# A change to a kernel

A Trainium2 kernel in raw Bass. Each change is traced through the code before it is run; then its result is given, and at the end why.

## The inputs

From the reference program:

~~~python
D_MODEL = 1024
BATCH = 1
SEQ = 512
DEPTH = 1
D_RNN = 1280
N_RNN_BLOCKS = 10
RNN_BLOCK = D_RNN // N_RNN_BLOCKS
RNN_CONV_WIDTH = 4
LRU_C = 8.0
N_HEADS = 8
HEAD_DIM = 128
D_ATTN = N_HEADS * HEAD_DIM
Q_BLOCK = 128
D_FF = 3 * D_MODEL
FFN_CONV_WIDTH = 3
RMS_EPS = 1e-6
SPLIT_SIZES = (D_RNN, D_RNN, D_ATTN, D_ATTN, D_ATTN, N_HEADS, 2 * D_MODEL)
D_IN = sum(SPLIT_SIZES)
N_MOD = 6
kernel_name = "hybrid_rglru_fox_convffn_adaln"
_drawn_inputs = setup_inputs
def setup_inputs(seed: int = 0) -> dict:
    key = jax.random.key(seed)
    ks = iter(jax.random.split(key, 40))
    nrm = lambda shape, s: jax.random.normal(next(ks), shape, jnp.float32) * s
    L = DEPTH
    a0 = jax.random.uniform(next(ks), (L, D_RNN), jnp.float32, 0.9, 0.999)
    return {
        "x": nrm((BATCH, SEQ, D_MODEL), 1.0),
        "c": nrm((BATCH, D_MODEL), 1.0),
        "w_ada": nrm((L, D_MODEL, N_MOD * D_MODEL), D_MODEL ** -0.5),
        "b_ada": nrm((L, N_MOD * D_MODEL), 0.01),
        "g_norm1": 1.0 + nrm((L, D_MODEL), 0.02),
        "w_in": nrm((L, D_MODEL, D_IN), D_MODEL ** -0.5),
        "w_rnn_conv": nrm((L, RNN_CONV_WIDTH, D_RNN), RNN_CONV_WIDTH ** -0.5),
        "b_rnn_conv": nrm((L, D_RNN), 0.01),
        "w_lru_a": nrm((L, N_RNN_BLOCKS, RNN_BLOCK, RNN_BLOCK), RNN_BLOCK ** -0.5),
        "b_lru_a": nrm((L, D_RNN), 0.01),
        "w_lru_i": nrm((L, N_RNN_BLOCKS, RNN_BLOCK, RNN_BLOCK), RNN_BLOCK ** -0.5),
        "b_lru_i": nrm((L, D_RNN), 0.01),
        "lru_lambda": jnp.log(a0) - jnp.log1p(-a0),
        "b_fgate": 3.0 + nrm((L, N_HEADS), 0.1),
        "w_proj_rnn": nrm((L, D_RNN, D_MODEL), D_RNN ** -0.5),
        "w_proj_attn": nrm((L, D_ATTN, D_MODEL), D_ATTN ** -0.5),
        "w_out": nrm((L, D_MODEL, D_MODEL), D_MODEL ** -0.5),
        "g_norm2": 1.0 + nrm((L, D_MODEL), 0.02),
        "w_ffn_up": nrm((L, D_MODEL, 2 * D_FF), D_MODEL ** -0.5),
        "w_ffn_conv": nrm((L, FFN_CONV_WIDTH, D_FF), FFN_CONV_WIDTH ** -0.5),
        "b_ffn_conv": nrm((L, D_FF), 0.01),
        "w_ffn_down": nrm((L, D_FF, D_MODEL), D_FF ** -0.5),
        "w_ada_final": nrm((D_MODEL, 2 * D_MODEL), D_MODEL ** -0.5),
        "b_ada_final": nrm((2 * D_MODEL,), 0.01),
        "g_final": 1.0 + nrm((D_MODEL,), 0.02),
    }
def setup_inputs(seed=0):
    import zlib
    import numpy as np
    out = dict(_drawn_inputs(seed))
    spreads = {}
    factors = {'b_ada': 3.691,
     'g_norm1': 5.088,
     'b_rnn_conv': 8.0,
     'b_lru_a': 35.389,
     'b_lru_i': 31.582,
     'b_fgate': 64.0,
     'g_norm2': 4.952,
     'b_ffn_conv': 37.322,
     'b_ada_final': 5.46,
     'g_final': 9.714}
    for name, (base, spread) in spreads.items():
        noise = np.random.default_rng([zlib.crc32(name.encode()), seed]).standard_normal(out[name].shape)
        drawn = base * np.exp(spread * noise) if base else spread * noise
        out[name] = __import__('jax').numpy.asarray(drawn.astype(out[name].dtype))
    for name, factor in factors.items():
        out[name] = (out[name] * factor).astype(out[name].dtype)
    return out
~~~

## The kernel

This version passes the check below. Parts that the changes do not touch are left out, as marked.

~~~python
import concourse.bass as bass
from concourse import mybir
from contextlib import ExitStack
FP32 = mybir.dt.float32
F32R = mybir.dt.float32r
BF16 = mybir.dt.bfloat16
ACT = mybir.ActivationFunctionType
ALU = mybir.AluOpType
AX_X = mybir.AxisListType.X
ds = bass.ds
P = 128
T = 512
NB = T // P
D = 1024
KD = D // P
DR = 1280
NR = DR // P
# ... lines 18 to 23 left out
RING = 2
# ... lines 25 to 31 left out
C_RNN = 0
C_MIX = C_RNN + NR
C_ATT = C_MIX + 2 * KD
# ... lines 35 to 52 left out
def hybrid_block(nc, x, c, w_ada, b_ada, g_norm1, w_in, w_rnn_conv, b_rnn_conv, w_lru_a, b_lru_a,
# ... lines 54 to 57 left out
    with ctx:
# ... lines 59 to 65 left out
        HI, LO = 0, 1
        h = at("h", 0, [P, 2, KD, T], F32R)
        wsplit = at("wsplit", 32, [P, RING, 2, 2048], F32R)
        wraw = at("wraw", 64, [P, RING, 2048])
# ... lines 70 to 95 left out
        diag1 = at("diag1", 184, [P, T])
        cact_rows = at("cact_rows", 188, [P, KD, P])
        merged_a = at("merged_a", 144, [P, KD, T])
# ... lines 99 to 120 left out
        ident = at("ident", 200, [P, P])
        ones = at("ones", 200.5, [P, P])
# ... lines 123 to 147 left out
        ps = ctx.enter_context(nc.psum_tensor("ps", [P, 8, T], FP32))
# ... lines 149 to 166 left out
        w_loaded = [sem(f"w_loaded{s}") for s in range(RING)]
# ... lines 168 to 177 left out
        w_hi = sem("w_hi")
        w_lo = sem("w_lo")
        w_used = sem("w_used")
# ... lines 181 to 211 left out
        fl_step = sem("fl_step")
# ... lines 213 to 232 left out
        sigr_done = sem("sigr_done")
        mixa_done = sem("mixa_done")
# ... lines 235 to 286 left out
        def landed(c0, i=0, stride=2):
            return 16 * (c0 // 2 + 1) + 8 * stride * i
        def whole(c0, i=0, stride=2):
            return c0 + RING + 1 + stride * i
        def first(c0, i=0, stride=2):
# ... lines 292 to 295 left out
        S_AT = [(2, 0), (4, 0), (2, P), (3, 0)]
# ... lines 297 to 300 left out
        PT_AT = {0: (5, 0, 0), 1: (6, 0, 4 * P), 3: (6, 3 * P, 7 * P), 2: (4, 2 * P, 8 * P)}
# ... lines 302 to 305 left out
        def _(sp):
            def load(c0, i, src, k, n, stride=2):
                s = c0 % 2
                sp.wait_ge(w_lo, c0 + 1 + stride * i)
                sp.dma_start(wraw[:, s, 0:k * n].rearrange("p (k n) -> p k n", k=k), src)\
# ... lines 311 to 340 left out
            with sp.Fori(1, NR // 2) as i:
# ... lines 342 to 345 left out
            load(C_MIX, 0, cols_of(w_in_v, COL_MR, P), KD, P)
            load(C_MIX + 1, 0, cols_of(w_in_v, COL_MR + P, P), KD, P)
            with sp.Fori(0, KD - 2) as j:
                load(C_MIX + 2, j, cols_of(w_pr_v, P * j, P), NR, P)
                load(C_MIX + 3, j, cols_of(w_in_v, COL_MR + 2 * P + P * j, P), KD, P)
                load_ada(4 + j, cols_of(w_ada_v, 4 * T + T * j, T))
            load(C_MIX + 14, 0, cols_of(w_pr_v, 6 * P, P), NR, P)
            load(C_MIX + 15, 0, cols_of(w_pr_v, 7 * P, P), NR, P)
# ... lines 354 to 360 left out
            sp.wait_ge(fl_step, 6)
# ... lines 362 to 364 left out
            with sp.Fori(4, 2 * H - 3, 4) as i4:
# ... lines 366 to 383 left out
            for idx in range(10, 12):
                load_up(idx - 9)
                load_ada(idx, cols_of(w_ada_v, T * idx, T))
            with sp.Fori(3, 7) as i:
                load_up(i)
                load_ada(9 + i, cols_of(w_adf_v, T * i - 3 * T, T))
            with sp.Fori(7, NF // 2) as i:
                load_up(i)
            with sp.Fori(0, NF // 4) as i:
                rows_of = w_dn_v[:, ds(4 * i, 4), :]
                load(C_DOWN, i, rows_of[:, 0:2], 2, D)
                load(C_DOWN + 1, i, rows_of[:, 2:4], 2, D)
            for b in range(NB):
                for half in range(2):
                    if b == NB - 1 and half == 1:
                        sp.wait_ge(o_last, 1)
                    else:
                        sp.wait_ge(o_add, 2 * b + half + 1)
                    cs = slice(T * half, T * half + T)
                    sp.dma_start(out_v[:, b, cs], o_nat[:, b, cs]).then_inc(out_stored, 16)
            sp.wait_ge(out_stored, 16 * 2 * NB)
        @block.gpsimd
        def _(pool):
            pool.memset(ident[:, :], 0.0).then_inc(consts, 1)
            pool.memset(maskb[:, :], 0.0).then_inc(consts, 1)
            pool.wait_ge(consts, 2)
            pool.affine_select(out=ident[:, :], in_=ident[:, :], compare_op=ALU.not_equal, fill=1.0,
                               base=0, pattern=[[-1, P]], channel_multiplier=1).then_inc(consts, 1)
            pool.affine_select(out=maskb[:, :], in_=maskb[:, :], compare_op=ALU.is_ge, fill=MASKED,
                               base=0, pattern=[[-1, P]], channel_multiplier=1).then_inc(consts, 1)
            pool.wait_ge(consts, 4)
            pool.tensor_copy(identb[:, :], ident[:, :]).then_inc(consts, 1)
            pool.memset(ones[:, :], 1.0).then_inc(consts, 1)
# ... lines 417 to 428 stand in the diff
                for t in range(2):
                    pool.wait_ge(sig_done, 4 * i + t + 1)
                    pool.wait_ge(conv_tap, 6 * i + 3 * t + 3)
                    pool.tensor_tensor(ig[:, t], ig[:, t], xc[:, t], ALU.mult).then_inc(ix_done, 1)
                for t in range(2):
# ... lines 434 to 439 stand in the diff
                    cs = slice(T * half, T * half + T)
                    pool.wait_ge(o_mul, 2 * b + half + 1)
                    pool.tensor_tensor(o_nat[:, b, cs], o_nat[:, b, cs], bc[:, 1, cs], ALU.add).then_inc(o_add, 1)
            for b in range(NB - 1):
                pool.wait_ge(x2_mul, 2 * b + 2)
                pool.tensor_tensor(x2[:, b, T:D], x2[:, b, T:D], x1_nat[:, b, T:D], ALU.add).then_inc(x2_add1, 1)
                if b:
                    shift(b - 1)
            shift(NB - 2)
            shift(NB - 1)
        @block.scalar
        def _(ae):
            def hi(c0, i=0, n=2048, stride=2):
                s = c0 % 2
                ae.wait_ge(w_loaded[s], landed(c0, i, stride))
                ae.wait_ge(w_used, c0 + 1 + stride * i)
                ae.activation(wsplit[:, s, HI, 0:n], wraw[:, s, 0:n], ACT.Copy).then_inc(w_hi, 1)
            def rows(a, r0, src, n):
                ae.dma_start(vrows[r0:r0 + n, a], src).then_inc(vec_loaded if a else vec_a_loaded, 16)
            def as_rows(v):
                return v.rearrange("(r p) -> r p", p=P)
            rows(0, V_BADA, as_rows(b_ada[0])[0:5 * KD], 5 * KD)
            rows(0, V_G1, as_rows(g_norm1[0]), KD)
            rows(0, V_CW, w_rnn_conv[0].rearrange("t (r p) -> (t r) p", p=P), 4 * NR)
            ae.wait_ge(c_loaded, 16)
            ae.activation(csig, ccol, ACT.Sigmoid).then_inc(csig_done, 1)
            rows(1, V_CB - V_ROWS_A, as_rows(b_rnn_conv[0]), NR)
            rows(1, V_BA - V_ROWS_A, as_rows(b_lru_a[0]), NR)
            rows(1, V_BI - V_ROWS_A, as_rows(b_lru_i[0]), NR)
            rows(1, V_LAM - V_ROWS_A, as_rows(lru_lambda[0]), NR)
            rows(1, V_G2 - V_ROWS_A, as_rows(g_norm2[0]), KD)
            rows(2, V_FW - V_ROWS_B, w_ffn_conv[0].rearrange("t (r p) -> (t r) p", p=P), 3 * NF)
            rows(2, V_FB - V_ROWS_B, as_rows(b_ffn_conv[0]), NF)
# ... lines 473 to 486 left out
            ae.activation(fws[:, HI].rearrange("p k h -> p (k h)"),
# ... lines 488 to 492 left out
            for k in range(KD):
                ae.wait_ge(h_tmp, k + 1)
                ae.activation(h[:, HI, k], htmp[:, k % 2], ACT.Identity,
                              bias=mod[:, M_SH1 + k:M_SH1 + k + 1]).then_inc(h_hi, 1)
            def conv_first(i, t):
# ... lines 498 to 501 left out
                else:
                    ae.wait_ge(w_used, whole(C_RNN, i))
# ... lines 504 to 506 left out
            def lru_high(i):
                ae.wait_ge(lru_loaded, 32 + 32 * i)
                wait_from(ae, gate_mm, 4 * i)
                ae.activation(lru_w[:, HI].rearrange("p a n d -> p (a n d)"),
                              lru_raw[:, :].rearrange("p a n d -> p (a n d)"), ACT.Copy)\
                  .then_inc(lru_hi, 1)
            def gates_first(i):
# ... lines 514 to 522 left out
                for t in range(2):
                    if t == 0:
                        ae.wait_ge(tile0, first(C_RNN + 1, i))
                    else:
                        ae.wait_ge(w_used, whole(C_RNN + 1, i))
# ... lines 528 to 554 left out
            with ae.Fori(1, NR // 2) as i:
                rnn_step(i)
            def branch_gate(j, c0, i=0):
                ae.wait_ge(w_used, whole(c0, i))
                ae.activation(merged_a[:, j], ps[:, 0 if c0 != C_MIX + 1 else 1, :], ACT.Sigmoid)\
                  .then_inc(sigr_done, 1)
            i = NR // 2 - 1
            hi(C_MIX + 1, 0, KD * P)
            gates_first(i)
            gates_exp(i, (0,))
            hi(C_MIX + 2, 0, NR * P)
# ... lines 566 to 568 left out
            branch_gate(0, C_MIX)
            branch_gate(1, C_MIX + 1)
            with ae.Fori(0, KD - 2) as j:
                hi(C_MIX + 3, j, KD * P)
                hi(C_MIX + 4, j, NR * P)
                branch_gate(j + 2, C_MIX + 3, j)
            hi(C_MIX + 15, 0, NR * P)
            ae.wait_ge(fl_step, 2)
            ae.activation(fl2[:, :], fl2[:, :], ACT.Exp).then_inc(fl_act, 1)
            ae.wait_ge(fl_step, 3)
            ae.activation(fl2[:, :], fl2[:, :], ACT.Ln).then_inc(fl_act, 1)
            hi(C_ATT)
            def qk_hi(i, t, which):
# ... lines 582 to 584 left out
                else:
                    ae.wait_ge(w_used, whole(c0, i, 4))
                ae.activation(qk[:, t, which, HI], ps[:, t, :], ACT.Copy,
                              scale=SCALE if which == 0 else 1.0).then_inc(att_hi, 1)
            def v_hi(i, half):
                if half == 0:
                    ae.wait_ge(tile0, first(C_ATT + 2, i, 4))
                else:
                    ae.wait_ge(w_used, whole(C_ATT + 2, i, 4))
                ae.activation(vh[:, HI, 2 * half:2 * half + 2].rearrange("p b d -> p (b d)"),
                              ps[:, half, :], ACT.Copy).then_inc(att_hi, 1)
            def gate_a(i, t):
                if t == 0:
                    ae.wait_ge(tile0, first(C_ATT - 1, i, 4))
                else:
                    ae.wait_ge(w_used, whole(C_ATT - 1, i, 4))
# ... lines 601 to 607 left out
            def probs_hi(i, t):
                for g, (bank, a, n, to) in enumerate(PT_EVAC):
                    ae.wait_ge(t_mm, 6 * (i - 1) + 3 * t + g + 1)
                    ae.activation(pt[:, HI, to:to + n], ps[:, bank, a:a + n], ACT.Copy).then_inc(pt_hi, 1)
            def y_hi(i, t):
                ae.wait_ge(pv_mm, 2 * (i - 1) + t + 1)
                ae.activation(yatt[:, HI, 2 * (i - 1) + t], ps[:, 7, :], ACT.Copy).then_inc(ya_hi, 1)
# ... lines 615 to 642 left out
            with ae.Fori(1, H // 2) as i:
# ... lines 644 to 655 left out
            for cc in range(4):
                if cc:
                    hi(C_PRA + 1 + cc)
                for t in range(2):
                    jt = 2 * cc + t
                    ae.wait_ge(mb_add, jt + 1)
                    ae.activation(h[:, HI, jt], mt[:, t], ACT.Copy).then_inc(mb_hi, 1)
# ... lines 663 to 679 left out
            for k in range(KD):
                ae.wait_ge(h2_tmp, k + 1)
                ae.activation(h[:, HI, k], htmp2[:, k % 2], ACT.Identity,
# ... lines 683 to 690 left out
            def down_hi(c0, i=0):
                hi(c0, i)
                for u in range(2):
                    n = 2 * (c0 - C_DOWN) + u
                    ae.wait_ge(act_done, n + 1 + 4 * i)
                    ae.activation(act_s[:, 2 * (c0 % 2) + u, HI], act[:, n + 4 * i], ACT.Copy)\
                      .then_inc(act_hi, 1)
            def up_step(i, following, weights=True):
                if weights:
                    hi(C_UP + 1, i)
                for t in range(2):
                    if t == 0:
                        ae.wait_ge(tile0, first(C_UP, i))
                    else:
                        ae.wait_ge(w_used, whole(C_UP, i))
# ... lines 706 to 715 left out
            with ae.Fori(1, NF // 2 - 1) as i:
                up_step(i, lambda i: hi(C_UP + 2, i))
            up_step(NF // 2 - 1, lambda i: down_hi(C_DOWN))
            with ae.Fori(0, NF // 4 - 1) as i:
# ... lines 720 to 736 left out
        def _(ve):
            F = FP32
            def lo(c0, i=0, n=2048, stride=2):
                s = c0 % 2
                ve.wait_ge(w_hi, c0 + 1 + stride * i)
                ve.tensor_tensor(wsplit[:, s, LO, 0:n], wraw[:, s, 0:n],
                                 wsplit[:, s, HI, 0:n].bitcast(F), ALU.subtract).then_inc(w_lo, 1)
            def ada(idx):
# ... lines 745 to 764 left out
                if not first_ones:
                    ve.wait_ge(ada_part, 8 * (idx - 3) + 8)
                    ve.tensor_copy(ada_split[:, HI], ada_acc[:, :]).then_inc(ada_hl, 1)
                    ve.wait_ge(ada_hl, 2 * (idx - N_START) + 1)
                    ve.tensor_tensor(ada_split[:, LO], ada_acc[:, :], ada_split[:, HI].bitcast(F), ALU.subtract)\
                      .then_inc(ada_hl, 1)
            def ada_store(idx, bank=6):
                ve.wait_ge(ada_mm, idx + 1)
                ve.tensor_tensor(ada_diag[:, :].rearrange("p (j n) -> p j n", j=4),
                                 ps[:, bank, :].rearrange("p (j n) -> p j n", j=4),
                                 ident[:, :].rearrange("p (a n) -> p a n", a=1).broadcast_to([P, 4, P]),
# ... lines 776 to 796 left out
            ve.sem_inc(w_lo, RING)
# ... lines 798 to 803 left out
            for k in range(KD):
                ve.tensor_scalar(cact_rows[:, k], ones[:, :], cact[:, k:k + 1], None, ALU.mult)\
# ... lines 806 to 816 left out
            for b in range(NB):
                ve.tensor_scalar(diag1[:, P * b:P * b + P], ident[:, :], rs1[:, b:b + 1], None, ALU.mult)\
# ... lines 819 to 828 left out
            ve.tensor_tensor(fws[:, LO].rearrange("p k h -> p (k h)"), fw[:, :, :].rearrange("p k h -> p (k h)"),
                             fws[:, HI].rearrange("p k h -> p (k h)").bitcast(F), ALU.subtract).then_inc(fw_lo, 1)
# ... lines 831 to 837 left out
            def h_low(k):
                ve.wait_ge(h_hi, k + 1)
                ve.scalar_tensor_tensor(h[:, LO, k], htmp[:, k % 2], mod[:, M_SH1 + k:M_SH1 + k + 1],
                                        h[:, HI, k].bitcast(F), ALU.add, ALU.subtract).then_inc(h_lo, 1)
# ... lines 842 to 856 left out
            def xr_split(i, t):
                wait_from(ve, gate_mm, 4 * i)
                ve.wait_ge(conv_tap, 6 * i + 3 * t + 3)
                ve.tensor_copy(xrs[:, t, HI], xc[:, t]).then_inc(xr_part, 1)
                ve.wait_ge(xr_part, 4 * i + 2 * t + 1)
                ve.tensor_tensor(xrs[:, t, LO], xc[:, t], xrs[:, t, HI].bitcast(F), ALU.subtract)\
                  .then_inc(xr_part, 1)
            def lru_low(i):
                ve.wait_ge(lru_hi, 1 + i)
                ve.tensor_tensor(lru_w[:, LO].rearrange("p a n d -> p (a n d)"),
                                 lru_raw[:, :].rearrange("p a n d -> p (a n d)"),
                                 lru_w[:, HI].rearrange("p a n d -> p (a n d)").bitcast(F), ALU.subtract)\
# ... lines 869 to 888 left out
            def y_split(i, t):
                ve.wait_ge(y_done, 2 * i + t + 1)
                ve.tensor_copy(yrnn[:, HI, 2 * i + t], gl[:, t]).then_inc(y_part, 1)
                ve.wait_ge(y_part, 4 * i + 2 * t + 1)
                ve.tensor_tensor(yrnn[:, LO, 2 * i + t], gl[:, t], yrnn[:, HI, 2 * i + t].bitcast(F),
                                 ALU.subtract).then_inc(y_part, 1)
            def rnn_step(i, inner=True):
                if inner:
                    lo(C_RNN + 1, i)
# ... lines 898 to 901 left out
                    decay(i - 1)
                conv(i, 1)
                xr_split(i, 1)
                lo(C_RNN + 2, i)
                if inner:
                    recur(i - 1, 0)
                    recur(i - 1, 1)
                    y_split(i - 1, 0)
                    y_split(i - 1, 1)
            ve.wait_ge(w_lo, RING + 2)
            rnn_step(0, inner=False)
            n = 1
            def lam_do(ins):
                nonlocal n
                ins.then_inc(lam_step, 1)
                n += 1
                ve.wait_ge(lam_step, n)
            ve.wait_ge(lam_exp, 1)
            lam_do(ve.tensor_scalar(lam_t, lam_e, 2.0, None, ALU.add))
            lam_do(ve.reciprocal(lam_t, lam_t))
            lam_do(ve.tensor_tensor(lam_t, lam_t, lam_e, ALU.mult))
            lam_do(ve.tensor_tensor(lam_u, lam_t, lam_t, ALU.mult))
            lam_do(ve.tensor_scalar(lam_p, lam_u, 2.0 / 17, 2.0 / 15, ALU.mult, ALU.add))
            for d in (13, 11, 9, 7, 5, 3, 1):
                lam_do(ve.tensor_tensor(lam_p, lam_p, lam_u, ALU.mult))
                lam_do(ve.tensor_scalar(lam_p, lam_p, 2.0 / d, None, ALU.add))
            lam_do(ve.tensor_tensor(lam_p, lam_p, lam_t, ALU.mult))
            lam_do(ve.tensor_scalar(lam_u, lam, -1.0, 0.0, ALU.mult, ALU.max))
            lam_do(ve.tensor_tensor(lam_p, lam_p, lam_u, ALU.add))
            lam_do(ve.tensor_scalar(sp_m8, lam_p, -LRU_C, None, ALU.mult))
            lam_do(ve.tensor_scalar(sp_p4, lam_p, LRU_C / 2, None, ALU.mult))
            assert n == LAM_STEPS
            ve.wait_ge(xT_stored, 16)
# ... lines 935 to 945 stand in the diff
            lo(C_MIX + 2, 0, NR * P)
            decay(i, (1,))
            recur(i, 0)
# ... lines 949 to 961 stand in the diff
            ve.tensor_scalar(fl1[:, :], ps[0:H, 3, :], bfg[:, 0:1], None, ALU.add).then_inc(fl_step, 1)
            ve.wait_ge(fl_step, 1)
            ve.scalar_tensor_tensor(fl2[:, :], fl1[:, :], -1.0, fl1[:, :], ALU.mult, ALU.min).then_inc(fl_step, 1)
            ve.wait_ge(fl_act, 1)
            ve.tensor_scalar(fl2[:, :], fl2[:, :], 1.0, None, ALU.add).then_inc(fl_step, 1)
            ve.tensor_scalar(fl1[:, :], fl1[:, :], 0.0, None, ALU.min).then_inc(fl_step, 1)
            ve.wait_ge(fl_act, 2)
            ve.wait_ge(fl_step, 4)
            ve.tensor_tensor(fl1[:, :], fl2[:, :], fl1[:, :], ALU.subtract).then_inc(fl_step, 1)
# ... lines 971 to 977 stand in the diff
            ve.tensor_copy(nFq[:, :, :].rearrange("p b h -> p (b h)"), ps[:, 3, 0:NB * H]).then_inc(fl_step, 1)
            ve.wait_ge(fl_step, 7)
            def qk_lo(i, t, which):
                n0 = 1 + 2 * which + t
                ve.wait_ge(att_hi, n0 + 6 * i)
                ve.scalar_tensor_tensor(qk[:, t, which, LO], ps[:, t, :], SCALE if which == 0 else 1.0,
                                        qk[:, t, which, HI].bitcast(F), ALU.mult, ALU.subtract)\
                  .then_inc(att_lo, 1)
            def v_lo(i, half):
                ve.wait_ge(att_hi, 5 + half + 6 * i)
                sl = slice(2 * half, 2 * half + 2)
                ve.tensor_tensor(vh[:, LO, sl].rearrange("p b d -> p (b d)"), ps[:, half, :],
                                 vh[:, HI, sl].rearrange("p b d -> p (b d)").bitcast(F), ALU.subtract)\
                  .then_inc(att_lo, 1)
            def scores_add(i, t):
                if t == 0:
                    ve.wait_ge(nF_loaded, 16 * i)
                for turn, qb in enumerate(S_ORDER):
                    n = P * (qb + 1)
                    bank, a = S_AT[qb]
                    pr = prob[:, t, P_AT[qb]:P_AT[qb] + n]
                    ve.wait_ge(s_mm, 8 * (i - 1) + 4 * t + S_READY[turn])
                    ve.scalar_tensor_tensor(pr, ps[:, bank, a:a + n], nFq[:, qb, ds(2 * (i - 1) + t, 1)],
                                            nFb[:, t, 0:n], ALU.subtract, ALU.add).then_inc(s_add, 1)
                    ve.wait_ge(s_add, 8 * (i - 1) + 4 * t + turn + 1)
                    ve.tensor_reduce(nmx[:, t, qb:qb + 1], pr, AX_X, ALU.max, negate=True).then_inc(s_max, 1)
            def probs_norm(i, t):
                ve.wait_ge(p_exp, 8 * (i - 1) + 4 * t + 4)
                ve.reciprocal(rsum[:, t], psum_row[:, t]).then_inc(p_rec, 1)
                ve.wait_ge(p_rec, 2 * (i - 1) + t + 1)
                for qb in range(NB):
                    pr = prob[:, t, P_AT[qb]:P_AT[qb] + P * (qb + 1)]
                    ve.tensor_scalar(pr, pr, rsum[:, t, qb:qb + 1], None, ALU.mult).then_inc(p_norm, 1)
            def probs_lo(i, t):
                for g, (bank, a, n, to) in enumerate(PT_EVAC):
                    ve.wait_ge(pt_hi, 6 * (i - 1) + 3 * t + g + 1)
                    ve.tensor_tensor(pt[:, LO, to:to + n], ps[:, bank, a:a + n],
                                     pt[:, HI, to:to + n].bitcast(F), ALU.subtract).then_inc(pt_lo, 1)
            def y_lo(i, t):
                ve.wait_ge(ya_hi, 2 * (i - 1) + t + 1)
                ve.tensor_tensor(yatt[:, LO, 2 * (i - 1) + t], ps[:, 7, :],
                                 yatt[:, HI, 2 * (i - 1) + t].bitcast(F), ALU.subtract).then_inc(ya_lo, 1)
            def att_step(i):
                scores_add(i, 0)
                lo(C_ATT, i, stride=4)
# ... lines 1023 to 1026 left out
                lo(C_ATT + 1, i, stride=4)
# ... lines 1028 to 1031 left out
                lo(C_ATT + 2, i, stride=4)
# ... lines 1033 to 1035 left out
                lo(C_ATT + 3, i, stride=4)
                v_lo(i, 0)
                v_lo(i, 1)
            lo(C_ATT + 1)
            qk_lo(0, 0, 0)
            qk_lo(0, 1, 0)
            lo(C_ATT + 2)
            qk_lo(0, 0, 1)
            qk_lo(0, 1, 1)
            lo(C_ATT + 3)
            v_lo(0, 0)
            v_lo(0, 1)
            with ve.Fori(1, H // 2) as i:
# ... lines 1049 to 1051 left out
            lo(C_PRA)
# ... lines 1053 to 1056 left out
            lo(C_PRA + 1)
# ... lines 1058 to 1060 left out
            for cc in range(4):
                if cc:
                    lo(C_PRA + 1 + cc)
                for t in range(2):
# ... lines 1065 to 1068 left out
                    else:
                        ve.wait_ge(w_used, whole(C_PRA + cc))
# ... lines 1071 to 1074 left out
                    ve.tensor_tensor(mt[:, t], mt[:, t], merged_a[:, jt], ALU.add).then_inc(mb_add, 1)
                for t in range(2):
                    jt = 2 * cc + t
                    ve.wait_ge(mb_hi, jt + 1)
                    ve.tensor_tensor(h[:, LO, jt], mt[:, t], h[:, HI, jt].bitcast(F), ALU.subtract)\
# ... lines 1080 to 1084 left out
            for cc in range(4):
                lo(C_OUT + 1 + cc)
                for t in range(2):
# ... lines 1088 to 1090 left out
                    else:
                        ve.wait_ge(w_used, whole(C_OUT + cc))
# ... lines 1093 to 1109 left out
            for b in range(NB):
                ve.tensor_scalar(diag[:, P * b:P * b + P], ident[:, :], rs2[:, b:b + 1], None, ALU.mult)\
# ... lines 1112 to 1114 left out
            def h2_low(k):
                ve.wait_ge(h2_hi, k + 1)
                ve.scalar_tensor_tensor(h[:, LO, k], htmp2[:, k % 2], mod[:, M_SH2 + k:M_SH2 + k + 1],
                                        h[:, HI, k].bitcast(F), ALU.add, ALU.subtract).then_inc(h2_lo, 1)
# ... lines 1119 to 1125 left out
            def down_lo(c0, i=0):
                lo(c0, i)
                for u in range(2):
# ... lines 1129 to 1131 left out
                    ve.tensor_tensor(act_s[:, sl, LO], act[:, n + 4 * i], act_s[:, sl, HI].bitcast(F),
                                     ALU.subtract).then_inc(act_lo, 1)
            def up_step(i, following, idx=None, weights=True):
                if weights:
                    lo(C_UP + 1, i)
# ... lines 1137 to 1147 left out
                for t in range(2):
# ... lines 1149 to 1151 left out
                    else:
                        ve.wait_ge(w_used, whole(C_UP + 1, i))
# ... lines 1154 to 1157 left out
            ve.wait_ge(w_lo, C_UP + RING + 2)
            up_step(0, lambda i: lo(C_UP + 2, i), weights=False)
            ve.wait_ge(bc_loaded, 48)
            with ve.Fori(1, 7) as i:
                up_step(i, lambda i: lo(C_UP + 2, i), 9 + i)
            ve.wait_ge(ada_out, 16)
            ve.scalar_tensor_tensor(bc[:, 2], bc[:, 2], 1.0, g_rows[:, :], ALU.add, ALU.mult).then_inc(bc_done, 1)
            with ve.Fori(7, NF // 2 - 1) as i:
                up_step(i, lambda i: lo(C_UP + 2, i))
            up_step(NF // 2 - 1, lambda i: down_lo(C_DOWN))
            with ve.Fori(0, NF // 4 - 1) as i:
# ... lines 1169 to 1204 left out
        def _(te):
            def mm3(dst, lhs, rhs, start, stop):
                te.matmul(dst, lhs(LO), rhs(HI), start=start, stop=False)
                te.matmul(dst, lhs(HI), rhs(LO), start=False, stop=False)
                return te.matmul(dst, lhs(HI), rhs(HI), start=False, stop=stop)
            def w_tile(s, k, t, n):
                return lambda part: wsplit[:, s, part, k * n + P * t:k * n + P * t + P]
            def features(x_, k):
                return lambda part: x_[:, part, k]
            def project(c0, x_, bank, t, n=256, kk=KD, ready=None):
                for k in range(kk):
                    if ready:
                        ready(k)
                    ins = mm3(ps[:, bank, :], w_tile(c0 % 2, k, t, n), features(x_, k), k == 0, k == kk - 1)
                return ins
            def project2(c0, x_, bank, ready):
                for k in range(KD):
                    ready(k)
                    for t in range(2):
                        ins = mm3(ps[:, bank + t, :], w_tile(c0 % 2, k, t, 256), features(x_, k),
                                  k == 0, k == KD - 1)
                        if k == KD - 1:
                            ins.then_inc(tile0 if t == 0 else w_used, 1)
            def ada_total(idx):
                te.wait_ge(ada_hl, 2 * (idx - N_START) + 2)
                te.wait_ge(ada_out, idx)
                te.matmul(ps[:, 6, :], ones_r[:, :], ada_split[:, LO], start=True, stop=False)
                te.matmul(ps[:, 6, :], ones_r[:, :], ada_split[:, HI], start=False, stop=True).then_inc(ada_mm, 1)
            def ada_whole(idx, bank, blocks=KD):
                for k in range(blocks):
                    if k % 4 == 0:
                        te.wait_ge(ada_first_loaded[2 * idx + k // 4], 16)
                    ins = te.matmul(ps[:, bank, :], cact_rows[:, k], ada_first[:, (2 * idx + k // 4) % 6, k % 4],
# ... lines 1238 to 1243 stand in the diff
            te.wait_ge(vec_a_loaded, 16 * 3)
            te.transpose(ps[:, 0, 0:V_ROWS_A], vrows[0:V_ROWS_A, 0], ident[0:V_ROWS_A, 0:V_ROWS_A])\
              .then_inc(vec_mm, 1)
            for b in range(NB):
                te.wait_ge(x_loaded[b], 16)
            for k in range(KD):
                if k >= 4:
                    te.wait_ge(xT_copied, k - 3)
                for b in range(NB):
                    ins = te.transpose(ps[:, 2 + k % 4, P * b:P * b + P], x_nat[:, b, P * k:P * k + P],
                                       ident[:, :])
                ins.then_inc(xT_mm, 1)
            ada_whole(1, 1)
            te.wait_ge(diag1_done, NB)
            te.matmul(ps[:, 7, :], ones[:, :], diag1[:, :], start=True, stop=True).then_inc(rs1_mm, 1)
            te.wait_ge(vec_loaded, 16 * 7)
            te.wait_ge(vec_ok, 1)
            nb_, nc_ = V_ROWS_B - V_ROWS_A, V_END - V_ROWS_B
            te.transpose(ps[:, 0, V_ROWS_A:V_ROWS_B], vrows[0:nb_, 1], ident[0:nb_, 0:nb_])
            te.transpose(ps[:, 0, V_ROWS_B:V_END], vrows[0:nc_, 2], ident[0:nc_, 0:nc_]).then_inc(vec_mm, 1)
            te.wait_ge(xT_copied, KD)
            ada_whole(2, 5)
            te.wait_ge(ada_out, 1)
            ada_whole(3, 6, KD // 2)
            te.wait_ge(ada_part, 8)
# ... lines 1269 to 1276 stand in the diff
                for t in range(2):
                    te.wait_ge(xr_part, 4 * i + 2 * t + 2)
                    for g in range(2):
                        mm3(ps[:, 4 + 2 * g + t, :], lambda part: lru_w[:, part, g, t],
                            lambda part: xrs[:, t, part], True, True).then_inc(gate_mm, 1)
            def rnn_step(i, peeled=False):
                te.wait_ge(w_lo, whole(C_RNN, i))
                if peeled:
                    project2(C_RNN, h, 0, lambda k: te.wait_ge(h_lo, k + 1))
                else:
                    te.wait_ge(conv_tap, 6 * i)
                    project(C_RNN, h, 0, 0).then_inc(tile0, 1)
                    project(C_RNN, h, 1, 1).then_inc(w_used, 1)
                te.wait_ge(w_lo, whole(C_RNN + 1, i))
                wait_from(te, gelu_done, 2 * i)
                project(C_RNN + 1, h, 2, 0).then_inc(tile0, 1)
                project(C_RNN + 1, h, 3, 1).then_inc(w_used, 1)
                rnn_gates(i)
            rnn_step(0, peeled=True)
            with te.Fori(1, NR // 2) as i:
                rnn_step(i)
            def gate_mr(c0, bank, i=0):
                te.wait_ge(w_lo, whole(c0, i))
                project(c0, h, bank, 0, P).then_inc(w_used, 1)
            def proj_rnn(c0, bank, i=0, y_ready=None):
                te.wait_ge(w_lo, whole(c0, i))
                project(c0, yrnn, bank, 0, P, NR, y_ready).then_inc(w_used, 1)
            te.wait_ge(conv_tap, 3 * NR)
            gate_mr(C_MIX, 0)
            gate_mr(C_MIX + 1, 1)
            te.wait_ge(gelu_done, NR)
            te.wait_ge(fw_lo, 1)
# ... lines 1309 to 1311 left out
            proj_rnn(C_MIX + 2, 2, 0, lambda k: te.wait_ge(y_part, 2 * k + 2))
            te.wait_ge(sigr_done, 2)
            gate_mr(C_MIX + 3, 0)
            ada_total(4)
            with te.Fori(1, KD - 2) as j:
                te.wait_ge(mixa_done, j)
                proj_rnn(C_MIX + 2, 2, j)
                te.wait_ge(sigr_done, j + 2)
                gate_mr(C_MIX + 3, 0, j)
                ada_total(4 + j)
            te.wait_ge(mixa_done, KD - 2)
            proj_rnn(C_MIX + 14, 2)
            proj_rnn(C_MIX + 15, 1)
            te.wait_ge(fl_step, 6)
            for b in range(NB):
                ins = te.transpose(ps[:, 3, H * b:H * b + H], nF[:, P * b:P * b + P], ident[0:H, 0:H])
            ins.then_inc(nFq_mm, 1)
            def qk_proj(i, which, t):
                c0 = C_ATT + which
                if t == 0:
                    te.wait_ge(w_lo, whole(c0, i, 4))
                project(c0, h, t, t).then_inc(tile0 if t == 0 else w_used, 1)
            def v_proj(i):
                te.wait_ge(w_lo, whole(C_ATT + 2, i, 4))
                s = C_ATT % 2
                for b in range(NB):
                    if b % 2 == 0:
                        te.wait_ge(att_lo, 3 + b // 2 + 6 * i)
                    for k in range(KD):
                        ins = mm3(ps[:, b // 2, 256 * (b % 2):256 * (b % 2) + 256],
                                  lambda part: h[:, part, k, P * b:P * b + P],
                                  lambda part: wsplit[:, s, part, 256 * k:256 * k + 256], k == 0, k == KD - 1)
                    if b == 1:
                        ins.then_inc(tile0, 1)
                ins.then_inc(w_used, 1)
            def gate_proj(i, t):
                if t == 0:
                    te.wait_ge(w_lo, whole(C_ATT - 1, i, 4))
                te.wait_ge(att_lo, 6 * (i - 1) + 5 + t)
                project(C_ATT - 1, h, t, t).then_inc(tile0 if t == 0 else w_used, 1)
            def scores(i, t):
# ... lines 1353 to 1358 stand in the diff
                    mm3(ps[:, bank, a:a + n], lambda part: qk[:, t, 0, part, P * qb:P * qb + P],
                        lambda part: qk[:, t, 1, part, 0:n], True, False)
                    te.matmul(ps[:, bank, a + n - P:a + n], identb[:, :], maskb[:, :], start=False, stop=True)\
                      .then_inc(s_mm, 1)
            def prob_transposes(i, t):
                te.wait_ge(p_norm, 8 * (i - 1) + 4 * t + 4)
                for kbs in ((0,), (1, 3), (2,)):
                    if kbs == (2,) and t == 0:
                        te.wait_ge(s_add, 8 * (i - 1) + 8)
                    for kb in kbs:
                        bank, a, _ = PT_AT[kb]
                        for qb in range(kb, NB):
                            at_ = a + P * (qb - kb)
                            pcol = P_AT[qb] + P * kb
                            ins = te.transpose(ps[:, bank, at_:at_ + P], prob[:, t, pcol:pcol + P], ident[:, :])
                    ins.then_inc(t_mm, 1)
            def weighted(i, t):
                te.wait_ge(pt_lo, 6 * (i - 1) + 3 * t + 3)
                if t == 1:
                    te.wait_ge(ya_lo, 2 * (i - 1) + 1)
                for kb in range(NB):
                    n = T - P * kb
                    a = PT_AT[kb][2]
                    ins = mm3(ps[:, 7, P * kb:T], lambda part: vh[:, part, kb, P * t:P * t + P],
                              lambda part: pt[:, part, a:a + n], kb == 0, kb == NB - 1)
                ins.then_inc(pv_mm, 1)
            def att_step(i):
                scores(i, 0)
                gate_proj(i, 0)
                scores(i, 1)
                gate_proj(i, 1)
                prob_transposes(i, 0)
                te.wait_ge(siga_done, 2 * (i - 1) + 1)
                qk_proj(i, 0, 0)
                weighted(i, 0)
                prob_transposes(i, 1)
                te.wait_ge(siga_done, 2 * (i - 1) + 2)
                qk_proj(i, 0, 1)
                weighted(i, 1)
                te.wait_ge(att_lo, 6 * i + 1)
                qk_proj(i, 1, 0)
                te.wait_ge(att_lo, 6 * i + 2)
                qk_proj(i, 1, 1)
# ... lines 1402 to 1408 stand in the diff
            te.wait_ge(att_lo, 2)
            qk_proj(0, 1, 1)
            v_proj(0)
            with te.Fori(1, H // 2) as i:
                att_step(i)
            last = H // 2
            scores(last, 0)
            gate_proj(last, 0)
            scores(last, 1)
            gate_proj(last, 1)
            def pra_first(k0, k1, t):
                for k in range(k0, k1):
                    te.wait_ge(ya_lo, k + 1)
                    ins = mm3(ps[:, t, :], w_tile(C_PRA % 2, k, t, 256), features(yatt, k), k == 0, k == KD - 1)
                return ins
            te.wait_ge(w_lo, whole(C_PRA))
            prob_transposes(last, 0)
            te.wait_ge(siga_done, KD - 1)
            pra_first(0, H - 2, 0)
            weighted(last, 0)
            prob_transposes(last, 1)
            te.wait_ge(siga_done, KD)
            pra_first(0, H - 2, 1)
            weighted(last, 1)
            for t in range(2):
                pra_first(H - 2, H - 1, t)
            for t in range(2):
                pra_first(H - 1, H, t).then_inc(tile0 if t == 0 else w_used, 1)
            for cc in range(1, 4):
                te.wait_ge(w_lo, whole(C_PRA + cc))
                for t in range(2):
                    jt = 2 * cc + t
                    if cc == 1:
                        te.wait_ge(s_add, 4 * H)
                    else:
                        te.wait_ge(mb_mul, jt - 3)
                    project(C_PRA + cc, yatt, 2 * (cc % 2) + t, t).then_inc(tile0 if t == 0 else w_used, 1)
            def x1_transposes(half, blocks=range(NB)):
                for b in blocks:
                    for j in range(4):
                        ins = te.transpose(ps[:, 4 + b, P * j:P * j + P], x1T[:, 4 * half + j, P * b:P * b + P],
                                           ident[:, :])
                    ins.then_inc(x1n_mm, 1)
            for cc in range(4):
                te.wait_ge(w_lo, whole(C_OUT + cc))
                for t in range(2):
                    jt = 2 * cc + t
                    bank = 2 * (cc % 2) + t
                    if cc < 2:
                        te.wait_ge(mb_mul, 5 + jt)
                    else:
                        te.wait_ge(x1_done, jt - 3)
                    project(C_OUT + cc, h, bank, t, ready=(lambda k: te.wait_ge(mb_lo, k + 1)) if jt == 0 else None)\
                        .then_inc(tile0 if t == 0 else w_used, 1)
                    if jt == 4:
                        te.wait_ge(x1_done, 4)
                        x1_transposes(0)
            te.wait_ge(x1n_done, NB)
            te.wait_ge(x1_done, KD)
            x1_transposes(1, (0, 1))
            te.wait_ge(sq_added, KD)
            for b in range(NB):
# ... lines 1471 to 1479 stand in the diff
                    project2(C_UP, h, 0, lambda k: te.wait_ge(h2_lo, k + 1))
                else:
                    te.wait_ge(fconv_tap, 4 * i)
                    project(C_UP, h, 0, 0).then_inc(tile0, 1)
                    project(C_UP, h, 1, 1).then_inc(w_used, 1)
                te.wait_ge(w_lo, whole(C_UP + 1, i))
                wait_from(te, act_done, 2 * i)
                project(C_UP + 1, h, 2, 0).then_inc(tile0, 1)
                project(C_UP + 1, h, 3, 1).then_inc(w_used, 1)
            up_step(0, peeled=True)
            te.wait_ge(x1n_done, 2 * NB)
            with te.Fori(1, 7) as i:
                up_step(i)
                ada_total(9 + i)
            with te.Fori(7, NF // 2) as i:
                up_step(i)
            def down_half(s, u, b, half, start, stop):
                return mm3(ps[:, 2 * b + half, :], lambda part: act_s[:, 2 * s + u, part, P * b:P * b + P],
                           lambda part: wsplit[:, s, part, D * u + T * half:D * u + T * half + T], start, stop)
            def down_chunk(c0, i=0, start=False):
                te.wait_ge(w_lo, whole(c0, i))
                te.wait_ge(act_lo, 2 * (c0 - C_DOWN) + 2 + 4 * i)
                for u in range(2):
                    for b in (2, 3, 0, 1):
                        if start and u == 0 and b == 2:
                            te.wait_ge(ada_out, 16)
                        if start and u == 0 and b == 0:
                            te.wait_ge(act_done, NF)
                        for half in range(2):
                            ins = down_half(c0 % 2, u, b, half, start and u == 0, False)
                ins.then_inc(w_used, 1)
            down_chunk(C_DOWN, start=True)
            down_chunk(C_DOWN + 1)
            with te.Fori(1, NF // 4 - 1) as i:
                down_chunk(C_DOWN, i)
                down_chunk(C_DOWN + 1, i)
            te.wait_ge(w_lo, whole(C_END - 2))
# ... lines 1517 to 1520 left out
            te.wait_ge(w_lo, whole(C_END - 1))
# ... lines 1522 to 1544 left out
~~~

## The check

Each version is built for the chip and then run in the instruction-level simulator with its race detector on. The run must end, and the outputs must be finite and agree with the reference within bounds. A version can fail by a data race, a semaphore race, a deadlock, NaN or inf, wrong values, a read of memory that it has not written, or a refusal by the build. The simulator fills memory that was never written with NaN and refuses most reads of bytes that still belong to an earlier tile.

## Change 1, to the kernel above

~~~diff
--- before.py
+++ after.py
@@ -417,12 +417,12 @@
             pool.memset(onesrow[:, :], 1.0).then_inc(consts, 1)
             pool.wait_ge(consts, 6)
             pool.tensor_copy(ones_r[:, :], ones[:, :]).then_inc(consts, 1)
-            def lo(c0):
+            def lo(c0, i=0, n=2048):
                 s = c0 % 2
-                pool.wait_ge(w_hi, c0 + 1)
-                pool.wait_ge(w_lo, c0 + RING)
-                pool.tensor_tensor(wsplit[:, s, LO], wraw[:, s], wsplit[:, s, HI].bitcast(FP32), ALU.subtract)\
-                    .then_inc(w_lo, 1)
+                pool.wait_ge(w_hi, c0 + 1 + 2 * i)
+                pool.wait_ge(w_lo, c0 + RING + 2 * i)
+                pool.tensor_tensor(wsplit[:, s, LO, 0:n], wraw[:, s, 0:n], wsplit[:, s, HI, 0:n].bitcast(FP32),
+                                   ALU.subtract).then_inc(w_lo, 1)
             lo(C_RNN)
             lo(C_RNN + 1)
             with pool.Fori(0, NR // 2) as i:
@@ -434,6 +434,8 @@
                     pool.wait_ge(gelu_done, 2 * i + t + 1)
                     pool.wait_ge(scan_done, 2 * i + t + 1)
                     pool.tensor_tensor(gl[:, t], gl[:, t], th[:, t], ALU.mult).then_inc(y_done, 1)
+            with pool.Fori(0, KD - 2) as j:
+                lo(C_MIX + 3, j, KD * P)
             lo(C_UP + 1)
             def shift(b):
                 for half in range(2 if b < NB - 1 else 1):
@@ -935,11 +937,6 @@
             ve.wait_ge(h_tmp, KD)
             with ve.Fori(1, NR // 2) as i:
                 rnn_step(i)
-            def gate_product(j, c0, i=0):
-                ve.wait_ge(sigr_done, j + 1)
-                ve.wait_ge(w_used, whole(c0, i))
-                ve.tensor_tensor(merged_a[:, j], ps[:, 2 if c0 != C_MIX + 15 else 1, :], merged_a[:, j], ALU.mult)\
-                  .then_inc(mixa_done, 1)
             i = NR // 2 - 1
             lo(C_MIX + 1, 0, KD * P)
             decay(i, (0,))
@@ -949,13 +946,19 @@
             recur(i, 1)
             y_split(i, 0)
             y_split(i, 1)
+            def gate_product(j, c0, i=0):
+                ve.wait_ge(sigr_done, j + 1)
+                ve.wait_ge(w_used, whole(c0, i))
+                ve.tensor_tensor(merged_a[:, j], ps[:, 2 if c0 != C_MIX + 15 else 1, :], merged_a[:, j], ALU.mult)\
+                  .then_inc(mixa_done, 1)
             with ve.Fori(0, KD - 2) as j:
-                lo(C_MIX + 3, j, KD * P)
                 ada(4 + j)
                 gate_product(j, C_MIX + 2, j)
+                ve.wait_ge(w_lo, whole(C_MIX + 3, j))
                 lo(C_MIX + 4, j, NR * P)
                 ada_store(4 + j)
             lo(C_MIX + 15, 0, NR * P)
+            gate_product(KD - 2, C_MIX + 14)
             ve.wait_ge(fl_mm, 1)
             ve.wait_ge(small_loaded, 32)
             ve.wait_ge(consts, 7)
@@ -971,7 +974,6 @@
             ve.wait_ge(fl_step, 5)
             ve.tensor_tensor_scan(nF[:, :], onesrow[:, :], fl1[:, :], 0.0, ALU.mult, ALU.add)\
               .then_inc(fl_step, 1)
-            gate_product(KD - 2, C_MIX + 14)
             lo(C_ATT)
             gate_product(KD - 1, C_MIX + 15)
             ve.wait_ge(nFq_mm, 1)
@@ -1238,6 +1240,9 @@
                                     start=k == 0, stop=k == KD - 1)
                 if blocks == KD:
                     ins.then_inc(ada_mm, 1)
+            def keep_clock(n):
+                for _ in range(n):
+                    te.matmul(ps[:, 0, 0:P], ones[:, :], ident[:, :], start=True, stop=True)
             te.sem_inc(w_used, RING)
             te.wait_ge(cact_row, KD)
             ada_whole(0, 6)
@@ -1269,8 +1274,7 @@
             te.matmul(ps[:, 6, :], ones[:, :], ada_acc[:, :], start=False, stop=True).then_inc(ada_mm, 1)
             te.wait_ge(consts, 8)
             te.wait_ge(vec_ok, 2)
-            for _ in range(6):
-                te.matmul(ps[:, 0, :], ones[:, :], diag1[:, :], start=True, stop=True)
+            keep_clock(26)
             def rnn_gates(i):
                 te.wait_ge(lru_lo, 2 + i)
                 wait_from(te, sig_done, 4 * i)
@@ -1353,6 +1357,7 @@
                 te.wait_ge(att_lo, 6 * (i - 1) + 4)
                 if t == 1:
                     te.wait_ge(s_add, 8 * (i - 1) + 4)
+                te.wait_ge(fl_step, 7)
                 for qb in S_ORDER:
                     n = P * (qb + 1)
                     bank, a = S_AT[qb]
@@ -1402,7 +1407,7 @@
                 v_proj(i)
             te.wait_ge(sigr_done, KD)
             qk_proj(0, 0, 0)
-            te.wait_ge(fl_step, 7)
+            te.wait_ge(mixa_done, KD)
             qk_proj(0, 0, 1)
             te.wait_ge(att_lo, 1)
             qk_proj(0, 1, 0)
@@ -1471,9 +1476,11 @@
                 ins = te.matmul(ps[:, 2, b:b + 1], sqacc[:, P * b:P * b + P], ones[:, 0:1], start=True, stop=True)
             ins.then_inc(ms2_mm, 1)
             x1_transposes(1, (2,))
+            keep_clock(8)
             te.wait_ge(diag_done, NB)
             te.matmul(ps[:, 3, :], ones[:, :], diag[:, :], start=True, stop=True).then_inc(rs2_mm, 1)
             x1_transposes(1, (3,))
+            keep_clock(8)
             def up_step(i, peeled=False):
                 te.wait_ge(w_lo, whole(C_UP, i))
                 if peeled:
~~~

### Trace

1. The hunks in order.
 - Pool `lo` gains `i` and `n`; it touches w_hi, w_lo, wraw and wsplit LO.
 - Pool gets a loop `lo(C_MIX + 3, j, KD * P)` for j = 0..5.
 - On the Vector queue, `gate_product` is defined later. Its loop loses `lo(C_MIX + 3, …)` and gains `ve.wait_ge(w_lo, whole(C_MIX + 3, j))`.
 - `gate_product(KD - 2, C_MIX + 14)` moves ahead of the fl steps (bank 2, merged_a[6], mixa_done).
 - A new `keep_clock(n)` writes ps bank 0, columns 0:128, from ones and ident. It is called with 26 in place of six 512-wide matmuls, then twice with 8 around the rs2 matmul.
 - `scores` gains a wait on fl_step 7. Before `qk_proj(0, 0, 1)` the wait becomes mixa_done KD.

2. Pool `lo`, legality and slices. wsplit is [P, 2, 2, 2048], so `wsplit[:, s, LO, 0:n]` with n = 1024 is in range, as is `wraw[:, s, 0:n]`. All operands are SBUF, as they must be, since the Trainium skill (PSUM) says GpSimd cannot touch PSUM. Old calls have i = 0, n = 2048 and compute the same waits as before. C_MIX = 10, so chunk C_MIX+3+2j is 13, 15, … 23, always slot 1, matching static `s = c0 % 2`.

3. Is w_lo still a strict sequence now that two queues increment it? It starts at RING = 2 and each chunk adds one, so chunk c finished means c+3.
 - j = 0: Vector's `lo(C_MIX + 2, 0, NR * P)` (chunk 12) brings w_lo to 15. Pool waits for 13+2 = 15, subtracts, and w_lo becomes 16. Vector waits for whole(13) = 16 before `lo(C_MIX + 4, 0)` (chunk 14), giving 17.
 - j = 1: Pool waits for 15+2 = 17, giving 18; Vector waits for 18, giving 19.
 - j = 5: Pool waits for 23+2 = 25, giving 26; Vector waits for 26, does chunk 24, giving 27. Then `lo(C_MIX + 15)` (chunk 25) gives 28.
 Each increment waits for the one before it on the other queue, so no value can be met by another increment. The sequence closes.

4. Data under those waits. Pool waits w_hi for c+1, so the HI half it reads is written. The Scalar `hi` had waited w_used for c+1, so the matmuls of chunk c-2 are finished with the LO half. The next raw load into the slot waits `w_lo, c0 + 1 + stride * i`: for chunk 15 that is 16, which is Pool's increment for chunk 13. The Tensor queue's `gate_mr(C_MIX + 3, 0, j)` waits whole(13+2j), again Pool's increment. Nothing is read early or overwritten early.

5. Can Pool arrive too late and close a cycle? Its loop stands after the last y_done (i = 4). That needs scan_done from `recur(i, 0)` and `recur(i, 1)`, which on the Vector queue precede the loop and the new wait. `y_split` then only needs y_done. Pool's chunk 13 needs `hi(C_MIX + 3, 0)`, which needs w_used of chunk 11, produced by `gate_mr(C_MIX + 1, 1)`. None of these needs chunk 13. In a middle trip j = 3, Vector's `ada(7)` and `gate_product(3, …)` need load_ada(7) and proj_rnn of chunk 18. The loads before load_ada(7) wait for lo of chunks 16 and 17, both from trip 2. proj_rnn of chunk 18 needs mixa_done 3, from trip 2. No cycle.

6. Does `ada(4 + j)` lose an order by no longer following `lo`? It overwrites ada_split, which the previous `ada_total` reads. The previous trip's `ada_store` waits `ada_mm, idx + 1` on the same queue, so that read is over. For j = 0 there is no earlier ada_total (the first is 4). The addresses of ada_split and the loading lines are left out. The dropped wait implied only that chunk 11's matmuls and the Scalar work before that `hi` were over. Of the rnn work, y_done already covers the gates and gelu. No printed line shows a conflict.

7. The moved `gate_product(KD - 2, C_MIX + 14)`. It waits sigr_done 7, supplied by `branch_gate(j + 2, …)` at j = 4, and w_used of chunk 24. The Tensor queue reaches `proj_rnn(C_MIX + 14, 2)` on mixa_done 6 and w_lo whole(24), both from the finished loop. Its wait `fl_step, 6` comes only after both projections. So the early product does not wait on any fl step, and the fl steps merely come later. mixa_done keeps its order 7, then 8. Bank 2 is next written by scores, much later.

8. Was fl_step 7 protecting more than bank 3 before `qk_proj(0, 0, 1)`? That projection writes bank 1, last filled by `proj_rnn(C_MIX + 15, 1)` and read by `gate_product(KD - 1, C_MIX + 15)`. That product makes mixa_done 8 = KD, exactly the new wait. On the Vector queue it follows `lo(C_ATT)` and precedes the nFq_mm wait, and the Tensor queue has issued the nF transposes already, so there is no cycle. Bank 3 is still being copied to nFq by Vector; the next bank 3 writer is scores (`S_AT` has (3, 0)), now behind fl_step 7. v_proj uses banks 0 and 1 only. Counting fl_step increments: 1, 2, 3, 4, 5, 6 with the scan, 7 with nFq; 7 is reached once and the wait inside the loop is then always met. For SBUF, qk[1] may now be written while the nFq copy runs. nFq is itself live through the attention, and the scan's completion was already awaited by fl_step 6. This closes.

9. `keep_clock(26)`. It stands after `consts, 8` (ident, ones and ones_r all written) and `vec_ok, 2`. Bank 0 held the vrows transposes; the replaced matmuls overwrote the whole bank at the same place, and the new ones touch 128 columns. ones and ident are [P, P] fp32, output 128 fp32 in one bank. Each has start and stop, so no group stays open, and nobody reads the result. `project2(C_RNN, h, 0, …)` starts afresh with `k == 0`; the Trainium skill (PSUM) states that first_mm clears bits for the bank and overwrites, and TensorE matmuls complete in order.

10. The two `keep_clock(8)`. Is bank 0 still being read? Its last filling is `C_OUT + 2`, t = 0 (jt = 4). The Tensor queue has waited `x1_done, KD` = 8 before `x1_transposes(1, (0, 1))`, and bank reuse by `x1_done, jt - 3` shows that counter follows the bank's reader, although the reading lines are left out. The intervening Tensor writes are banks 4 to 7, 2 (ms2) and 3 (rs2). The next use, project2 of C_UP, starts bank 0 again, and its readers wait for tile0. ident and ones are still used by x1_transposes and the rs2 matmul, so their bytes are alive. No bank conflict follows.

11. Weighing. No fault certain on some or all schedules was found. The riskiest new access is Pool's write of wsplit slot 1 LO with w_lo shared between two queues; `pool.wait_ge(w_lo, c0 + RING + 2 * i)` and `ve.wait_ge(w_lo, whole(C_MIX + 3, j))` close it. The remaining doubt is the unprinted allocation of ada_split. The forecast is a pass.

Verdict before the run: it passes the check (chance of passing: 90 in 100).

### Result

The version passed the check.

## Why change 1 passed

A near version was refused by the build:

~~~text
ValueError: I-519 (InstTensorTensor): ins[0], tensor 'ps', is in PSUM, which the Pool engine (nc.gpsimd) cannot read or write, and the compiler refuses it. Issue this instruction on nc.vector or nc.scalar, or give it a tensor in SBUF
  line 1547, in kernel: hybrid_block(nc, *args)
  line 405, in hybrid_block: @block.gpsimd
  line 443, in _: gate_product(j, C_MIX + 2, j)
  line 441, in gate_product: pool.tensor_tensor(merged_a[:, j], ps[:, bank, :], merged_a[:, j], ALU.mult).then_inc(mixa_done, 1)
~~~

From that version to this one:

~~~diff
--- before.py
+++ after.py
@@ -418,10 +418,10 @@
             pool.wait_ge(consts, 6)
             pool.tensor_copy(ones_r[:, :], ones[:, :]).then_inc(consts, 1)
-            def lo(c0):
+            def lo(c0, i=0, n=2048):
                 s = c0 % 2
-                pool.wait_ge(w_hi, c0 + 1)
-                pool.wait_ge(w_lo, c0 + RING)
-                pool.tensor_tensor(wsplit[:, s, LO], wraw[:, s], wsplit[:, s, HI].bitcast(FP32), ALU.subtract)\
-                    .then_inc(w_lo, 1)
+                pool.wait_ge(w_hi, c0 + 1 + 2 * i)
+                pool.wait_ge(w_lo, c0 + RING + 2 * i)
+                pool.tensor_tensor(wsplit[:, s, LO, 0:n], wraw[:, s, 0:n], wsplit[:, s, HI, 0:n].bitcast(FP32),
+                                   ALU.subtract).then_inc(w_lo, 1)
             lo(C_RNN)
             lo(C_RNN + 1)
@@ -435,13 +435,6 @@
                     pool.wait_ge(scan_done, 2 * i + t + 1)
                     pool.tensor_tensor(gl[:, t], gl[:, t], th[:, t], ALU.mult).then_inc(y_done, 1)
-            def gate_product(j, c0, i=0):
-                pool.wait_ge(sigr_done, j + 1)
-                pool.wait_ge(w_used, whole(c0, i))
-                bank = 1 if c0 == C_MIX + 15 else 2
-                pool.tensor_tensor(merged_a[:, j], ps[:, bank, :], merged_a[:, j], ALU.mult).then_inc(mixa_done, 1)
             with pool.Fori(0, KD - 2) as j:
-                gate_product(j, C_MIX + 2, j)
-            gate_product(KD - 2, C_MIX + 14)
-            gate_product(KD - 1, C_MIX + 15)
+                lo(C_MIX + 3, j, KD * P)
             lo(C_UP + 1)
             def shift(b):
@@ -954,10 +947,17 @@
             y_split(i, 0)
             y_split(i, 1)
+            def gate_product(j, c0, i=0):
+                ve.wait_ge(sigr_done, j + 1)
+                ve.wait_ge(w_used, whole(c0, i))
+                ve.tensor_tensor(merged_a[:, j], ps[:, 2 if c0 != C_MIX + 15 else 1, :], merged_a[:, j], ALU.mult)\
+                  .then_inc(mixa_done, 1)
             with ve.Fori(0, KD - 2) as j:
-                lo(C_MIX + 3, j, KD * P)
                 ada(4 + j)
+                gate_product(j, C_MIX + 2, j)
+                ve.wait_ge(w_lo, whole(C_MIX + 3, j))
                 lo(C_MIX + 4, j, NR * P)
                 ada_store(4 + j)
             lo(C_MIX + 15, 0, NR * P)
+            gate_product(KD - 2, C_MIX + 14)
             ve.wait_ge(fl_mm, 1)
             ve.wait_ge(small_loaded, 32)
@@ -976,4 +976,5 @@
               .then_inc(fl_step, 1)
             lo(C_ATT)
+            gate_product(KD - 1, C_MIX + 15)
             ve.wait_ge(nFq_mm, 1)
             ve.tensor_copy(nFq[:, :, :].rearrange("p b h -> p (b h)"), ps[:, 3, 0:NB * H]).then_inc(fl_step, 1)
@@ -1357,4 +1358,5 @@
                 if t == 1:
                     te.wait_ge(s_add, 8 * (i - 1) + 4)
+                te.wait_ge(fl_step, 7)
                 for qb in S_ORDER:
                     n = P * (qb + 1)
@@ -1406,5 +1408,5 @@
             te.wait_ge(sigr_done, KD)
             qk_proj(0, 0, 0)
-            te.wait_ge(fl_step, 7)
+            te.wait_ge(mixa_done, KD)
             qk_proj(0, 0, 1)
             te.wait_ge(att_lo, 1)
~~~

The easiest break was the engine that takes the extra work. Pool may be given `lo(C_MIX + 3, j, KD * P)`, because its operands `wsplit` and `wraw` come from `at(...)`, while only `ps` is a `psum_tensor`. The near version instead gave Pool `pool.tensor_tensor(merged_a[:, j], ps[:, bank, :], …)`, and the build refused `ins[0], tensor 'ps'`. The message and the Trainium skill (PSUM) agree: GpSimd cannot access PSUM. Here `ve.tensor_tensor(merged_a[:, j], ps[:, 2 if c0 != C_MIX + 15 else 1, :], …)` keeps that read on Vector.

The second risk is `w_lo`, which Pool and Vector already both incremented and now increment in turn. For `j` = 0, chunk 12 brings it to 15. Pool waits `c0 + RING + 2 * i` = 15 and makes it 16. Vector waits `whole(C_MIX + 3, j)` = 16 before chunk 14. At `j` = 5 the values are 25, 26 and 27. Each increment waits for the other queue's previous one.

The third is bank 1. `ve.wait_ge`-guarded `gate_product(KD - 1, C_MIX + 15)` reads it, and `te.wait_ge(mixa_done, KD)` holds `qk_proj(0, 0, 1)` until that read is over. Bank 3, under the nFq copy, is next written by `scores`, behind `fl_step` 7. The near run shows only the PSUM refusal; it does not test these orders.

On a chip. No chip run of this version is shown, and a pass in the simulator leaves that open.

The trace in hindsight. The forecast was right. Step 2 rules out the near version's refusal, and steps 3 and 8 carry the ordering.

Step 3: "now that two queues increment it" is false as a novelty; before the change Pool already incremented `w_lo` in `lo(C_RNN)`, `lo(C_RNN + 1)` and `lo(C_UP + 1)`. What is new is the alternation within the loop.

Step 5: "chunks 16 and 17, both from trip 2" is false; chunk 16 = 14 + 2·1 is from trip 1, and only 17 = 13 + 2·2 is from trip 2. "only needs y_done" is also false: `y_split` waits on `y_part` too, its own first increment.

Step 6: "implied only" is false; `w_hi` also follows `w_loaded`, so the raw chunk had landed.

The pass settles for the simulator the doubt over `ada_split`'s place. Steps 5, 6 and 10 rested on left-out lines (`recur`, the `ada` body, the reader behind `x1_done`).

To carry over. When work moves to Pool, check that none of its operands lies in PSUM. Where the moved instruction shares a counting semaphore with another queue, check that no value waited for can be met by another increment; here each increment waits for the other queue's previous one.
